# A change to a kernel

A Trainium2 kernel in Tile. Each change is traced through the code before it is run; then its result is given, and at the end why.

## The inputs

From the reference program:

~~~python
D_MODEL = 1024
BATCH = 1
SEQ = 1024
DEPTH = 1
N_META = 16
EPS = 1e-6
D_FF = 2816
CHUNK = 64
A_DK = 128
A_DV = 128
A_HEADS = D_MODEL // A_DV
A_CONV = 4
A_WK = A_HEADS * A_DK
A_WV = A_HEADS * A_DV
B_N = 64
B_HEADS = D_MODEL // B_N
B_W = B_HEADS * B_N
W_LORA = 64
AA_LORA = 64
G_LORA = 160
B_GN_EPS = B_N * 1e-5
B_COLS = 3 * B_W + W_LORA + AA_LORA + G_LORA
IN_SIZES = (A_WK, A_WK, A_WV, A_WV, A_HEADS, A_HEADS, B_COLS, D_MODEL, D_MODEL)
IN_TOTAL = sum(IN_SIZES)
kernel_name = "meta_macaron_deltanet_rwkv7_hybrid"
_drawn_inputs = setup_inputs
def setup_inputs(seed: int = 0) -> dict:
    key = jax.random.key(seed)
    ks = jax.random.split(key, 32)
    f32 = jnp.float32
    def nrm(k, shape, scale):
        return jax.random.normal(k, shape, f32) * scale
    def gain(k, shape):
        return 1.0 + 0.02 * jax.random.normal(k, shape, f32)
    dt = jnp.exp(jax.random.uniform(ks[8], (DEPTH, A_HEADS), f32, np.log(1e-3), np.log(1e-1)))
    return {
        "x": nrm(ks[0], (BATCH, SEQ, D_MODEL), 1.0),
        "meta_tokens": nrm(ks[1], (N_META, D_MODEL), 1.0),
        "ffn1_norm": gain(ks[2], (DEPTH, D_MODEL)),
        "ffn1_w_gu": nrm(ks[3], (DEPTH, D_MODEL, 2 * D_FF), D_MODEL ** -0.5),
        "ffn1_w_down": nrm(ks[4], (DEPTH, D_FF, D_MODEL), D_FF ** -0.5),
        "mix_norm": gain(ks[5], (DEPTH, D_MODEL)),
        "w_in": nrm(ks[6], (DEPTH, D_MODEL, IN_TOTAL), D_MODEL ** -0.5),
        "a_conv_w": nrm(ks[7], (DEPTH, A_CONV, 2 * A_WK + A_WV), A_CONV ** -0.5),
        "a_log_rate": jnp.log(jax.random.uniform(ks[9], (DEPTH, A_HEADS), f32, 1.0, 16.0)),
        "a_dt_bias": dt + jnp.log(-jnp.expm1(-dt)),
        "a_out_norm": gain(ks[10], (DEPTH, A_DV)),
        "b_shift_mu": jax.random.uniform(ks[11], (DEPTH, B_COLS), f32, 0.0, 1.0),
        "b_w0": jax.random.uniform(ks[12], (DEPTH, B_W), f32, -6.5, -1.5),
        "b_w_up": nrm(ks[13], (DEPTH, W_LORA, B_W), 0.5 * W_LORA ** -0.5),
        "b_a0": nrm(ks[14], (DEPTH, B_W), 0.1),
        "b_a_up": nrm(ks[15], (DEPTH, AA_LORA, B_W), AA_LORA ** -0.5),
        "b_g_up": nrm(ks[16], (DEPTH, G_LORA, B_W), G_LORA ** -0.5),
        "b_k_k": 0.85 + 0.05 * jax.random.normal(ks[17], (DEPTH, B_W), f32),
        "b_k_a": 1.0 + 0.05 * jax.random.normal(ks[18], (DEPTH, B_W), f32),
        "b_r_k": nrm(ks[19], (DEPTH, B_HEADS, B_N), 0.1),
        "b_ln_gain": gain(ks[20], (DEPTH, B_W)),
        "b_ln_bias": nrm(ks[21], (DEPTH, B_W), 0.02),
        "w_out": nrm(ks[22], (DEPTH, D_MODEL, D_MODEL), D_MODEL ** -0.5),
        "ffn2_norm": gain(ks[23], (DEPTH, D_MODEL)),
        "ffn2_w_gu": nrm(ks[24], (DEPTH, D_MODEL, 2 * D_FF), D_MODEL ** -0.5),
        "ffn2_w_down": nrm(ks[25], (DEPTH, D_FF, D_MODEL), D_FF ** -0.5),
        "final_norm": gain(ks[26], (D_MODEL,)),
    }
def setup_inputs(seed=0):
    import zlib
    import numpy as np
    out = dict(_drawn_inputs(seed))
    spreads = {}
    factors = {'ffn1_norm': 5.68,
     'mix_norm': 3.77,
     'a_out_norm': 30.28,
     'b_w_up': 8.0,
     'b_a0': 6.094,
     'b_k_k': 151.496,
     'b_k_a': 4.226,
     'b_ln_gain': 200.0,
     'b_ln_bias': 200.0,
     'ffn2_norm': 23.717,
     'final_norm': 22.074}
    for name, (base, spread) in spreads.items():
        noise = np.random.default_rng([zlib.crc32(name.encode()), seed]).standard_normal(out[name].shape)
        drawn = base * np.exp(spread * noise) if base else spread * noise
        out[name] = __import__('jax').numpy.asarray(drawn.astype(out[name].dtype))
    for name, factor in factors.items():
        out[name] = (out[name] * factor).astype(out[name].dtype)
    return out
~~~

## The kernel

This version passes the check below. Parts that the changes do not touch are left out, as marked.

~~~python
import math
from contextlib import ExitStack
import numpy as np
import concourse.bass as bass
import concourse.tile as tile
from concourse import mybir
F32 = mybir.dt.float32
F32R = mybir.dt.float32r
AF = mybir.ActivationFunctionType
ALU = mybir.AluOpType
P = 128
D = 1024
KD = D // P
NMETA = 16
SEQ = 1024
T = NMETA + SEQ
DFF = 2816
NF = DFF // P
GROUPS = [6, 6, 5, 5]
SEGS = [(0, 528, 16), (528, 512, 0)]
FULL = 512
CB = 64
NCB = FULL // CB
CA = 128
NCA = FULL // CA
NPAIR = NCB // 2
NBLK = 4 * (2 * NPAIR + NCA)
CDEC = math.exp(-0.5)
EPS = 1e-6
NJ = 8
WB = 2
AHEAD = 1
S1 = 3
HK = KD // 2
HF = NF // 2
NTMP = 8
PK = {}
# ... lines 38 to 43 left out
NPK = _c
CK = {}
# ... lines 46 to 50 left out
NCK = _c
NSB = CK["rsA"][0]
def shape_constants():
    c = np.zeros((P, NCK), np.float32)
    def put(name, a):
        o, w = CK[name]
        c[: a.shape[0], o : o + w] = a
    r = np.arange(P)
    put("ones", np.ones((P, P)))
    put("ident", np.eye(P))
    blk = (r[:, None] // 64 == r[None, :] // 64).astype(np.float32)
    put("bd", blk)
    put("cmat", np.eye(P) - blk / 64.0)
    i = r[:, None] % 64
    t = np.arange(64)[None, :]
    put("mB", np.concatenate([(i < t), (i <= t)], 1).astype(np.float32))
    put("mA", np.where(r[:, None] <= r[None, :], 0.0, -1e30))
    im = np.arange(64)[:, None] % 32
    put("mBm", (im < np.arange(16)[None, :]).astype(np.float32))
    rs = np.ones(528)
    rs[0] = 0
    rs[16::64] = 0
    put("rsB", np.tile(rs, (P, 1)))
# ... lines 74 to 76 left out
    put("rsA", np.tile(rs, (P, 1)))
# ... lines 78 to 85 left out
def build(tc, nc, a):
    ctx = ExitStack()
    with ctx:
        g = K()
        g.tc, g.nc, g.a = tc, nc, a
        nc.scalar.preload_act_table_set("natural_log_exp_and_others")
        const = ctx.enter_context(tc.tile_pool(name="const", bufs=1))
        wp = ctx.enter_context(tc.tile_pool(name="wp", bufs=2))
        dram = ctx.enter_context(tc.tile_pool(name="dram", bufs=1, space=bass.MemoryType.DRAM))
        g.mmctx = ctx.enter_context(ExitStack())
        main_banks(g, 2, 3, 8)
        g.const, g.wp, g.dram = const, wp, dram
        g.ck = const.tile([P, NSB], F32, name="ck")
        nc.gpsimd.dma_start(g.ck[:, :P], a["ck"][:, :P])
        g.pk = const.tile([P, NPK], F32, name="pk")
        nc.gpsimd.dma_start(g.pk, a["pk"])
        def pv(n):
            o, w = PK[n]
            return g.pk[:, o : o + w]
        nc.vector.tensor_scalar(pv("omu"), pv("mu"), -1.0, 1.0, op0=ALU.mult, op1=ALU.add)
        nc.vector.tensor_scalar(pv("oka"), pv("ka"), -1.0, 1.0, op0=ALU.mult, op1=ALU.add)
        for n in ("w0", "a0"):
            nc.vector.tensor_scalar(pv(n), pv(n), -1.0, None, op0=ALU.mult)
        g.C = lambda n: g.ck[:, CK[n][0] : CK[n][0] + CK[n][1]]
        g.V = lambda n, i=0: g.pk[:, PK[n][0] + i : PK[n][0] + i + 1]
        hdr = [dram.tile([KD, P, sn], F32, name=f"hdr{s}") for s, (_, sn, _) in enumerate(SEGS)]
        mdr = [dram.tile([NJ, P, FULL], F32, name=f"mdr{s}") for s in range(2)]
        g.hdr, g.mdr = hdr, mdr
        g.sdr = dram.tile([NJ, 2, P, P], F32, name="sdr")
        g.gdr = [dram.tile([NJ, FULL], F32, name=f"gdr{s}") for s in range(2)]
        g.rdr = dram.tile([P, FULL], F32, name="rdr")
        g.h2dr = dram.tile([KD, P, FULL], F32, name="h2dr")
        g.h3dr = dram.tile([KD, P, FULL], F32, name="h3dr")
        g.hid = dram.tile([NF, P, T], F32, name="hid")
        g.worder, g.wready, g.wfetched, g.wused = list(weight_order()), [], 0, 0
        ffn1(g)
        middle(g)
        ffn2(g)
def split(g, src, hi, lo):
    g.nc.scalar.activation(hi, src, AF.Copy)
    g.nc.vector.tensor_tensor(lo, src, hi.bitcast(F32), op=ALU.subtract)
LORA = (56, 57, 58)
USES = {"segment": LORA, "new_b": (48, 40, 32), "new_a": (8, 0, 16), "gates": (24, 59, 67)}
def schedule():
    last = 2 * NJ - 1
    yield "segment", 0
    for act in ("new_b", "new_a", "operands", "inverses"):
        yield act, 0
    for it in range(last + 1):
        if it == NJ - 1:
# ... lines 136 to 140 left out
        for act in order.split():
            if act == "segment":
                yield act, 1
            elif act[-1] == "+":
                yield act[:-1], it + 1
            else:
                yield act, it
REGULAR = "merge_blocks new_b+ new_a+ chains operands+ inverses+ gates finish"
SWITCH = "gates segment new_b+ new_a+ merge_blocks operands+ chains finish inverses+"
FINAL = "gates merge_blocks chains fill finish"
def weight_order():
    def down_order(n):
        f = 0
        for G in GROUPS:
            for _ in range(2 if f + G == NF else 1):
                for m in range(KD):
                    yield f"wdn{n}", (m, slice(None), slice(f, f + G)), G
            f += G
    def tiles(cts, j=0):
        for ct in cts:
            yield "win", (ct + j % NJ,), KD
    yield from down_order(1)
    for act, it in schedule():
        yield from tiles(USES.get(act, ()), 0 if act == "segment" else it)
    for _ in range(2):
        for m in range(KD):
            yield "wout", (m,), KD
    yield from down_order(2)
def fetchw(g):
    name, idx, kk = g.worder[g.wfetched]
    g.wfetched += 1
    raw = g.wp.tile([P, KD, P], F32, name="wraw", tag="wraw", bufs=2)
    g.nc.sync.dma_start(raw[:, :kk, :], g.a[name][idx])
    w = g.wp.tile([P, 2, KD, P], F32R, name="w", tag="w", bufs=WB)
    split(g, raw[:, :kk, :], w[:, 0, :kk, :], w[:, 1, :kk, :])
    g.wready.append((name, idx, w))
def loadw(g, name, *idx):
    while g.wfetched < min(g.wused + 1 + AHEAD, len(g.worder)):
        fetchw(g)
    g.wused += 1
    n, i, w = g.wready.pop(0)
    assert (n, i) == (name, idx)
    return w
def main_banks(g, w, n, banks=6):
    g.mmctx.close()
    g.mmw = w
    pool = lambda name, bufs: g.mmctx.enter_context(
        g.tc.tile_pool(name=name, bufs=bufs, space=bass.MemoryType.PSUM, reuse_waits="tile"))
    g.mm = pool("mm", n)
    g.mx = pool("mx", banks - n * w)
def mm_tile(g, name, n=512):
    t = g.mm.tile([P, 512 * g.mmw], F32, name=name, tag="mm")
    o = 512 - n // 2 if n > 512 else 0
    return t[:, o : o + n]
def mm3(g, ps, w, kk, rhs):
    n = 3 * kk
    i = 0
    for k in range(kk):
        hi, lo = rhs(k)
        for l, r in ((w[:, 0, k, :], hi), (w[:, 0, k, :], lo), (w[:, 1, k, :], hi)):
            g.nc.tensor.matmul(ps, lhsT=l, rhs=r, start=i == 0, stop=i == n - 1)
            i += 1
class Rms:
    def __init__(self, g, sq, n, add_on=None):
        self.g, self.sq, self.n, self.acc, self.k = g, sq, n, None, 0
        self.eng = add_on or g.nc.vector
    def square(self, src):
        t = self.sq()
        self.g.nc.scalar.activation(t[:, : self.n], src, AF.Square)
        return t
    def add(self, src):
        t = self.square(src)
        if self.acc is not None:
            nxt = self.sq()
            self.eng.tensor_tensor(nxt[:, : self.n], self.acc[:, : self.n], t[:, : self.n], op=ALU.add)
            t = nxt
        self.acc = t
    def finish(self, out, last=None):
        g, nc = self.g, self.g.nc
        ts = [self.acc] + ([] if last is None else [self.square(last)])
        for c0, cn in halves(self.n):
            ps = g.mx.tile([P, 512], F32, name="nps", tag="mx")
            for i, t in enumerate(ts):
                nc.tensor.matmul(ps[:, :cn], lhsT=g.C("ones"), rhs=t[:, c0 : c0 + cn],
                                 start=i == 0, stop=i == len(ts) - 1)
            o = out[:, c0 : c0 + cn]
            nc.scalar.activation(o, ps[:, :cn], AF.Ln, bias=g.V("eps"), scale=1.0 / D)
            nc.scalar.activation(o, o, AF.Exp, scale=-0.5)
def rstd(g, sp, src, n, on_pe):
    nc = g.nc
    rs = sp.tile([P, n], F32, name="nrs", tag="nrs", bufs=2)
    sq = lambda: sp.tile([P, n], F32, name="nsq", tag="nsq", bufs=3)
    if on_pe:
        ps = [g.mx.tile([P, 512], F32, name="nps", tag="mx")[:, :cn] for _, cn in halves(n)]
        for k in range(KD):
            t = sq()
            nc.scalar.activation(t, src(k), AF.Square)
            for p, (c0, cn) in zip(ps, halves(n)):
                nc.tensor.matmul(p, lhsT=g.C("ones"), rhs=t[:, c0 : c0 + cn], start=k == 0, stop=k == KD - 1)
# ... lines 240 to 243 left out
    else:
        r = Rms(g, sq, n, nc.gpsimd)
        for k in range(KD):
            r.add(src(k))
        r.finish(rs)
    return rs
def first_half(g, sp, hs, gname, n, b, on_pe):
    src = lambda k: hs[k][:, :n]
    rs = rstd(g, sp, src, n, on_pe)
    for k in range(KD):
        g.nc.vector.scalar_tensor_tensor(src(k), src(k), g.V(gname, k), rs, op0=ALU.mult, op1=ALU.mult)
        bk = b["21" if k >= HK else "11"][:, k % HK]
        split(g, src(k), bk[:, 0, :], bk[:, 1, :])
def second_half(g, sp, hs, gname, n, b, on_pe):
    nc = g.nc
    src = lambda k: hs[k][:, n : 2 * n]
    rs = rstd(g, sp, src, n, on_pe)
    def put(name, k, x):
        split(g, x, b[name][:, k, 0, :], b[name][:, k, 1, :])
    for k in range(HK):
        x11, x12, x22 = hs[k][:, :n], src(k), src(k + HK)
        for i, x in ((k, x12), (k + HK, x22)):
            nc.vector.scalar_tensor_tensor(x, x, g.V(gname, i), rs, op0=ALU.mult, op1=ALU.mult)
        nc.vector.tensor_tensor(x11, x12, x11, op=ALU.subtract)
        t3 = sp.tile([P, n], F32, name="t3", tag="nsq", bufs=3)
        nc.gpsimd.tensor_tensor(t3, x22, x12, op=ALU.subtract)
        nc.vector.tensor_tensor(x12, x22, x11, op=ALU.subtract)
        put("t2", k, x12)
        put("t3", k, t3)
    for k in range(HK):
        put("t1", k, hs[k][:, :n])
    for k in range(HK):
        x21 = hs[k + HK][:, :n]
        nc.gpsimd.tensor_tensor(x21, x21, src(k), op=ALU.subtract)
        put("t4", k, x21)
    for k in range(HK):
        put("22", k, src(k + HK))
def quarters(g, which, p, gu):
    nc = g.nc
    a = g.wp.tile([P, KD, P], F32, name="wraw", tag="wraw", bufs=2)
    nc.sync.dma_start(a, g.a[f"wgu{which}"][p, gu])
    c = g.wx.tile([P, KD, P], F32, name="wrx", tag="wrx")
    nc.sync.dma_start(c, g.a[f"wgu{which}"][p + HF, gu])
    w = {}
    def put(pool, tag, bufs, src, *names):
        t = pool.tile([P, 2, src.shape[1], P], F32R, name=tag, tag=tag, bufs=bufs)
        split(g, src, t[:, 0], t[:, 1])
        for i, n in enumerate(names):
            w[n] = t[:, :, i * HK : (i + 1) * HK]
    a11, a12, a21, a22 = a[:, :HK], a[:, HK:], c[:, :HK], c[:, HK:]
    yield w
    put(g.wp, "w", WB, a, "11", "12")
    yield
    put(g.wx, "w22", 2, a22, "22")
    nc.gpsimd.tensor_tensor(a22, a21, a22, op=ALU.add)
    nc.gpsimd.tensor_tensor(a21, a11, a21, op=ALU.subtract)
    nc.gpsimd.tensor_tensor(a11, a22, a11, op=ALU.subtract)
    nc.gpsimd.tensor_tensor(a12, a12, a11, op=ALU.subtract)
    yield
    put(g.wx, "w24", 1, a, "s2", "s4")
    yield
    put(g.wp, "w", WB, c, "s3", "s1")
    yield
def all_steps(q):
    w = next(q)
    for _ in q:
        pass
    return w
def gate_up(g, which, n, w, b):
    nc = g.nc
    def product(wn, bn):
        l, r = w[wn], b[bn]
        ps = mm_tile(g, "pg", n)
        for c0, cn in halves(n):
            i = 0
            for k in range(HK):
                for x, y in ((0, 0), (0, 1), (1, 0)):
                    nc.tensor.matmul(ps[:, c0 : c0 + cn], lhsT=l[:, x, k, :], rhs=r[:, k, y, c0 : c0 + cn],
                                     start=i == 0, stop=i == 3 * HK - 1)
                    i += 1
        return ps
    def add(o, x, y, eng=nc.vector):
        eng.tensor_tensor(o, x, y, op=ALU.add)
    with g.tc.tile_pool(name="gs", bufs=1, reuse_waits="tile") as sp:
        tile = lambda name: sp.tile([P, n], F32, name=name, tag="gs", bufs=10)
        for p in range(HF):
            for gu in range(2):
                step = lambda: None
                if (p, gu) == (HF - 1, 1):
                    fetchw(g)
                else:
                    q = quarters(g, which, *((p, 1) if gu == 0 else (p + 1, 0)))
                    nxt = next(q)
                    step = lambda: next(q)
                c11, c12, c21, c22 = c = [tile(x) for x in ("c11", "c12", "c21", "c22")]
                nc.scalar.activation(c11, product("11", "11"), AF.Copy)
                p2 = product("12", "21")
                step()
                add(c12, c11, product("s2", "t2"))
                add(c11, c11, p2)
                add(c21, c12, product("s3", "t3"))
                step()
                add(c12, c12, product("s4", "22"))
                p4 = product("22", "t4")
                step()
                p5 = product("s1", "t1")
                add(c22, c21, p5)
                add(c21, c21, p4)
                add(c12, c12, p5)
                step()
                if gu == 0:
                    gate = c
                    for x in c:
                        g.last_silu = nc.scalar.activation(x, x, AF.Silu)
                else:
                    for i, (x, y) in enumerate(zip(c, gate)):
                        nc.vector.tensor_tensor(x, x, y, op=ALU.mult)
                        nc.sync.dma_start(g.hid[p + HF * (i // 2)][:, i % 2 * n : (i % 2 + 1) * n], x)
                w = nxt
def down(g, sp, hs, which, chunks, hooks, bufs):
    nc = g.nc
    tot = sum(n for _, n in chunks)
    f0 = 0
    for G in GROUPS:
        hid = []
        for f in range(f0, f0 + G):
            raw = sp.tile([P, tot], F32, name="hr", tag="hr", bufs=2)
            nc.sync.dma_start(raw, g.hid[f][:, :tot])
            hd = sp.tile([P, 2, tot], F32R, name="hd", tag="hd", bufs=bufs)
            split(g, raw, hd[:, 0, :], hd[:, 1, :])
            hid.append(hd)
        last = f0 + G == NF
        if last:
            hooks.before_last()
        for ci, cs in enumerate([[c] for c in chunks] if last else [chunks]):
            for m in range(KD):
                wd = loadw(g, f"wdn{which}", m, slice(None), slice(f0, f0 + G))
                for t0, n in cs:
                    pd = mm_tile(g, "pd", n)
                    for c0, cn in halves(n):
                        sl = slice(t0 + c0, t0 + c0 + cn)
                        mm3(g, pd[:, c0 : c0 + cn], wd, G, lambda k: (hid[k][:, 0, sl], hid[k][:, 1, sl]))
                    hv = hs[m][:, t0 : t0 + n]
                    nc.vector.scalar_tensor_tensor(hv, pd, 0.5, hv, op0=ALU.mult, op1=ALU.add)
                if last:
                    hooks.after_block(ci, m)
        f0 += G
def ffn1(g):
    tc, nc = g.tc, g.nc
    n = T // 2
    with ExitStack() as ctx:
        g.wx = ctx.enter_context(tc.tile_pool(name="wx", bufs=1, reuse_waits="tile"))
        bp = ctx.enter_context(tc.tile_pool(name="f1b", bufs=1, side="right", reuse_waits="tile"))
        b = {x: bp.tile([P, HK, 2, n], F32R, name=f"b{x}") for x in ("22", "t4", "t1", "21", "t3", "t2", "11")}
        with tc.tile_pool(name="f1n", bufs=1, reuse_waits="tile") as sp:
            hs = [sp.tile([P, T], F32, name=f"h{k}") for k in range(KD)]
            for s in range(2):
                for k in range(KD):
                    sl = slice(s * n, (s + 1) * n)
                    (nc.sync if s or k % 2 else nc.scalar).dma_start(hs[k][:, sl], g.a["hT"][k][:, sl])
            w = all_steps(quarters(g, 1, 0, 0))
            nc.sync.dma_start(g.ck[:, P:], g.a["ck"][:, P:NSB])
            first_half(g, sp, hs, "g1", n, b, True)
            second_half(g, sp, hs, "g1", n, b, True)
        gate_up(g, 1, n, w, b)
    xctx = ExitStack()
    with tc.tile_pool(name="f1", bufs=1, reuse_waits="tile") as sp:
        hs = [sp.tile([P, T], F32, name=f"h{k}") for k in range(KD)]
        for k in range(KD):
            nc.scalar.dma_start(hs[k], g.a["hT"][k])
        hooks = K()
        def before_last():
            g.upctx = ExitStack()
            g.up = g.upctx.enter_context(tc.tile_pool(name="up", bufs=1, side="right", reuse_waits="tile"))
            g.un = xctx.enter_context(tc.tile_pool(name="un", bufs=1, side="right", reuse_waits="tile"))
            with tc.issue_after(g.last_silu.ins):
                nc.scalar.preload_act_table_set("natural_log_exp_and_others")
            hooks.rms = [Rms(g, lambda: g.un.tile([P, 528], F32, name="nsq", tag="nsq", bufs=4), n)
                         for _, n, _ in SEGS]
            hooks.todo = []
        def after_block(s, m):
            t0, n, _ = SEGS[s]
            r = hooks.rms[s]
            r.add(hs[m][:, t0 : t0 + n])
            nc.sync.dma_start(g.hdr[s][m], hs[m][:, t0 : t0 + n])
            if m == KD - 1:
                rs = g.un.tile([P, 528], F32, name="nrs", tag="nrs", bufs=2)
                r.finish(rs)
                if s == 0:
                    g.u = []
                    hooks.todo = [(k, rs) for k in range(KD)]
                else:
                    nc.sync.dma_start(g.rdr, rs[:, :n])
            if s == 1:
                k, rs = hooks.todo.pop(0)
                t = g.un.tile([P, 528], F32, name="nt", tag="nt", bufs=3)
                nc.vector.scalar_tensor_tensor(t, hs[k][:, :528], g.V("gm", k), rs, op0=ALU.mult, op1=ALU.mult)
                g.u.append(u_tile(g, t))
        hooks.before_last, hooks.after_block = before_last, after_block
        down(g, sp, hs, 1, [c[:2] for c in SEGS], hooks, 8)
        xctx.close()
def ffn2(g):
    tc, nc = g.tc, g.nc
    n = FULL
    main_banks(g, 1, 6, 8)
    with ExitStack() as ctx:
        g.wx = ctx.enter_context(tc.tile_pool(name="wx", bufs=1, reuse_waits="tile"))
        bp = ctx.enter_context(tc.tile_pool(name="f2b", bufs=1, reuse_waits="tile"))
        b = {x: bp.tile([P, HK, 2, n], F32R, name=f"b{x}") for x in ("11", "21")}
        with tc.tile_pool(name="f2n", bufs=1, reuse_waits="tile") as sp:
            hs = [sp.tile([P, SEQ], F32, name=f"hh{k}") for k in range(KD)]
            for s in range(2):
                for k in range(KD):
                    nc.sync.dma_start(hs[k][:, s * n : (s + 1) * n], g.hdr[1][k] if s else g.h2dr[k])
            first_half(g, sp, hs, "g2", n, b, True)
            for m, ho in wout(g, g.mg, lambda m: hs[m][:, n:]):
                nc.sync.dma_start(g.h3dr[m], ho)
            g.upctx.close()
            bp = ctx.enter_context(tc.tile_pool(name="f2c", bufs=1, side="right", reuse_waits="tile"))
            b.update({x: bp.tile([P, HK, 2, n], F32R, name=f"b{x}") for x in ("22", "t4", "t1", "t3", "t2")})
            w = all_steps(quarters(g, 2, 0, 0))
            second_half(g, sp, hs, "g2", n, b, False)
        gate_up(g, 2, n, w, b)
    with tc.tile_pool(name="f2", bufs=1, reuse_waits="tile") as sp:
        hs = [sp.tile([P, SEQ], F32, name=f"hh{k}") for k in range(KD)]
        for s in range(2):
            for k in range(KD):
                nc.scalar.dma_start(hs[k][:, s * n : (s + 1) * n], g.h3dr[k] if s else g.h2dr[k])
        hooks = K()
        hooks.before_last = lambda: None
        big = lambda name: sp.tile([P, 4, n], F32, name=name, tag="hd", bufs=8)
        def after_block(s, m):
            blk = lambda k: hs[k][:, s * n : (s + 1) * n]
            if m == 0:
                a = hooks.a = big("fa")
                it = iter(range(100))
                hooks.rms = Rms(g, lambda: a[:, next(it) % 3, :], n)
            if m < KD - 1:
                hooks.rms.add(blk(m))
                return
            rs = hooks.a[:, 3, :]
            hooks.rms.finish(rs, blk(m))
            o4 = [big("fo") for _ in range(s + 1)]
            for k in range(KD):
                o = o4[k // 4 % len(o4)][:, k % 4, :]
                if k % 3 == 2:
                    nc.scalar.activation(o, blk(k), AF.Identity, scale=g.V("gf", k))
# ... lines 491 to 496 left out
def middle(g):
    tc, nc = g.tc, g.nc
    g.mmctx.close()
    with ExitStack() as ctx:
        g.ch = ctx.enter_context(tc.tile_pool(name="ch", bufs=2, space=bass.MemoryType.PSUM, reuse_waits="tile"))
        ctx.callback(g.mmctx.close)
        ep = lambda name, bufs=1: ctx.enter_context(tc.tile_pool(name=name, bufs=bufs, reuse_waits="tile"))
# ... lines 504 to 506 left out
        g.carB = ms.tile([P, 27], F32, name="carB")
        g.carA = ms.tile([P, 24, 3], F32, name="carA")
        g.nrate = ms.tile([P, 1], F32, name="nrate")
        nc.scalar.activation(g.nrate[64:72], g.V("lr")[64:72], AF.Exp)
        nc.vector.tensor_scalar(g.nrate[64:72], g.nrate[64:72], -1.0, None, op0=ALU.mult)
        g.BKp = ms.tile([P, NCB // 2, 2, P], F32, name="BKp")
        nc.gpsimd.memset(g.BKp, 0.0)
        g.Yb = [ms.tile([P, 2 * NPAIR, CB], F32, name=f"Yb{i}") for i in range(2)]
        g.Ya = [ms.tile([P, NCA, CA], F32, name=f"Ya{i}") for i in range(2)]
        g.XA = ms.tile([CB, NCA, 2, 2, 16], F32, name="XA")
        g.Ub = ms.tile([115, 32, 32], F32, name="Ub")
        for t in (*g.Yb, *g.Ya, g.XA, g.Ub):
            nc.gpsimd.memset(t, 0.0)
        g.bkpm = ms.tile([P, 2, 64], F32, name="bkpm")
        nc.gpsimd.memset(g.bkpm, 0.0)
        g.bkm = ms.tile([P, 64], F32, name="bkm")
        nc.gpsimd.memset(g.bkm, 0.0)
        g.uvm = [ms.tile([64, P], F32, name=f"uvm{i}") for i in range(2)]
# ... lines 525 to 534 left out
def fill(g, q):
    nc = g.nc
    def add(m):
        ho = tmp_tile(g, "ho")[:, :FULL]
        nc.sync.dma_start(ho, g.hdr[0][m][:, SEGS[0][2] :])
        return ho
    for m, ho in wout(g, merged(g, 0, range(NJ)), add):
        nc.sync.dma_start(g.h2dr[m], ho)
    g.mg = merged(g, 1, range(NJ - 1))
def tmp_tile(g, name, w=528):
    return g.st.tile([P, w], F32, name=name, tag="tmp", bufs=NTMP)
def ch3(ap, c):
    return ap.rearrange("p (a b) -> p a b", b=c)
def segment(g, s):
    nc = g.nc
    t0, n, off = SEGS[s]
    if s:
# ... lines 552 to 554 left out
        for k in range(KD):
            hk = tmp_tile(g, "uh")
            nc.sync.dma_start(hk[:, :n], g.hdr[s][k])
            nc.vector.scalar_tensor_tensor(hk[:, :n], hk[:, :n], g.V("gm", k), rs[:, :n], op0=ALU.mult, op1=ALU.mult)
            g.u.append(u_tile(g, hk[:, :n]))
    main_banks(g, *((1, S1) if s else (2, 2)))
    c = g.seg = K()
    c.s, c.n, c.off, c.u = s, n, off, g.u
    lora(g, c)
def u_tile(g, src):
    uk = g.up.tile([P, 2, 528], F32R, name="uk", tag="uk", bufs=8)
    n = src.shape[-1]
    split(g, src, uk[:, 0, :n], uk[:, 1, :n])
    return uk
def merged(g, s, js):
    mg = []
    for j in js:
        mr = tmp_tile(g, "mr")
        g.nc.sync.dma_start(mr[:, :FULL], g.mdr[s][j])
        mg.append(u_tile(g, mr[:, :FULL]))
    return mg
def wout(g, mg, add):
    for m in range(KD):
        ho = add(m)
        w = loadw(g, "wout", m)
        ps = mm_tile(g, "pwo")
        mm3(g, ps, w, KD, lambda k: (mg[k][:, 0, :FULL], mg[k][:, 1, :FULL]))
        g.nc.vector.tensor_tensor(ho, ps, ho, op=ALU.add)
        yield m, ho
def proj(g, c, ct, full=False):
    w = loadw(g, "win", ct)
    lo, n = (c.off, FULL) if full else (0, c.n)
    ps = mm_tile(g, "pp", n)
    for c0, cn in halves(n):
        sl = slice(lo + c0, lo + c0 + cn)
        mm3(g, ps[:, c0 : c0 + cn], w, KD, lambda k: (c.u[k][:, 0, sl], c.u[k][:, 1, sl]))
    return ps
def shifted(g, c, ct, i, name, tag="tmp"):
    nc, n = g.nc, c.n
    ps = proj(g, c, ct)
    o = g.st.tile([P, 531], F32, name=name, tag=tag, bufs=NTMP if tag == "tmp" else 1)
# ... lines 596 to 604 left out
    return o
def sigm(nc, e, src, **kw):
    nc.scalar.activation(e, src, AF.Exp, **kw)
    nc.scalar.activation(e, e, AF.Ln, bias=1.0)
    nc.scalar.activation(e, e, AF.Exp, scale=-1.0)
def lora(g, c):
# ... lines 611 to 615 left out
    c.ws, c.as_ = [g.st.tile([P, 528], F32R, name=x, tag=x)[:, :n] for x in ("ws", "as")]
# ... lines 617 to 621 left out
    c.gd = g.st.tile([P, 2, FULL], F32R, name="gds", tag="gds")
# ... lines 623 to 631 left out
    nc.vector.tensor_tensor(m[sl, :n], m[sl, :n], x[sl, :n], op=ALU.add)
    nc.vector.tensor_scalar(m[sl, :n], m[sl, :n], g.nrate[sl], None, op0=ALU.mult)
    rs = tmp_tile(g, "rsA")[sl, :n]
    nc.sync.dma_start(rs, g.a["ck"][sl, NSB + 16 - off : NSB + 16 - off + n])
    nc.vector.tensor_tensor_scan(c3[sl, :n], rs, m[sl, :n], 0.0, op0=ALU.mult, op1=ALU.add)
    sigm(nc, c3[0:64, :n], c3[0:64, :n], scale=-1.0)
    c.g3 = g.st.tile([96, FULL], F32R, name="g3", tag="g3")
# ... lines 639 to 643 left out
    tk = g.st.tile([P, NCA, 24], F32, name="tk", tag="tk", bufs=2)
    ps = g.mx.tile([P, 512], F32, name="tkp", tag="mx")
# ... lines 646 to 649 left out
    nc.vector.tensor_copy(tk[:, :, 0:16], pv)
    nc.vector.tensor_scalar(tk[:, :, 16:24], pv[:, :, 0:8], -1.0, None, op0=ALU.mult)
    c.tk = tk
    if c.s == 0:
        tkm = g.st.tile([16, 24], F32, name="tkm", tag="tkm")
        ps = g.mx.tile([P, 512], F32, name="tkp2", tag="mx")
        nc.tensor.matmul(ps[:16, :16], lhsT=c3[:, 0:16], rhs=g.C("sel"), start=True, stop=True)
        nc.vector.tensor_copy(tkm[:, 0:16], ps[:16, :16])
        nc.vector.tensor_scalar(tkm[:, 16:24], ps[:16, 0:8], -1.0, None, op0=ALU.mult)
        c.tkm = tkm
        c.c3m = g.st.tile([72, 16], F32, name="c3m", tag="c3m")
        nc.vector.tensor_copy(c.c3m[64:72], c3[64:72, 0:16])
def halves(n):
    return [(0, n // 2), (n // 2, n // 2)] if n > 512 else [(0, n)]
def colsum_rsqrt(g, lhsT, sq, out, n, scale, eps, bias=None, pool="mx"):
    nc = g.nc
    for c0, cn in halves(n):
        ps = getattr(g, pool).tile([P, 512], F32, name="cs", tag=pool)
        nc.tensor.matmul(ps[:, :cn], lhsT=lhsT, rhs=sq[:, c0 : c0 + cn], start=True, stop=True)
        nc.scalar.activation(out[:, c0 : c0 + cn], ps[:, :cn], AF.Ln, bias=eps, scale=scale)
    if bias is None:
        nc.scalar.activation(out[:, :n], out[:, :n], AF.Exp, scale=-0.5)
    else:
        nc.scalar.activation(out[:, :n], out[:, :n], AF.Exp, scale=-0.5, bias=bias)
def new_b(g, it):
# ... lines 675 to 684 left out
    up = st.tile([P, 3, P], F32R, name="up", tag="up")
# ... lines 686 to 689 left out
    for c0, cn in halves(n):
        pw = g.mx.tile([P, 512], F32, name="pw", tag="mx")
# ... lines 692 to 695 left out
        pa = g.mx.tile([P, 512], F32, name="pa", tag="mx")
# ... lines 697 to 704 left out
    EN = sw
# ... lines 706 to 709 left out
    gam = q.gam = st.tile([P, NCB], F32, name="gam", tag="gam", bufs=2)
    nc.gpsimd.tensor_copy(gam.unsqueeze(2), ELx[:, :, CB : CB + 1])
    if meta:
        elm = q.elm = st.tile([P, 17], F32, name="elm", tag="elm", bufs=2)
# ... lines 714 to 716 left out
    UV = q.UV = st.tile([P, NCB, P], F32, name="UV", tag="UV", bufs=2)
    UVq = UV.rearrange("p (a q) m -> p a q m", q=2)
    k = shifted(g, c, 40 + j, 8 + j, "kB")
    ps = g.mx.tile([P, 512], F32, name="vbp", tag="mx")
# ... lines 721 to 726 left out
    if meta:
        ps = g.mx.tile([P, 512], F32, name="vbm", tag="mx")
# ... lines 729 to 739 left out
    BK = q.BK = st.tile([P, NPAIR, 4, CB], F32, name="BK", tag="BK")
# ... lines 741 to 743 left out
    AR = q.AR = st.tile([P, NCB, 2, CB], F32, name="AR", tag="AR", bufs=2)
    nc.vector.tensor_tensor(AR[:, :, 0, :], ch3(kkn[:, fs], CB), ELx[:, :, 0:CB], op=ALU.mult)
    if meta:
        arm = q.arm = st.tile([P, 16], F32, name="arm", tag="arm", bufs=2)
# ... lines 748 to 751 left out
    bv = q.bv = st.tile([P, FULL], F32, name="bv", tag="bv", bufs=2)
    nc.vector.scalar_tensor_tensor(bv, r[:, fs], V("rk", j), k[:, fs], op0=ALU.mult, op1=ALU.mult)
    ps = g.mx.tile([P, 512], F32, name="bon", tag="mx")
# ... lines 755 to 757 left out
def new_a(g, q):
# ... lines 759 to 761 left out
    kq = q.kq = st.tile([P, 2, 528], F32, name="kq", tag="kq", bufs=2)
    for wi, base in ((0, 8), (1, 0), (2, 16)):
# ... lines 764 to 781 left out
        if wi < 2:
            nc.scalar.activation(sg[:, :n], acc[:, :n], AF.Square)
            colsum_rsqrt(g, g.C("ones"), sg, sg, n, 1.0, V("eps"), bias=V("lnq") if wi == 1 else None)
            nc.vector.tensor_tensor(kq[:, wi, :n], acc[:, :n], sg[:, :n], op=ALU.mult)
    Va = q.Va = st.tile([P, NCA, P], F32, name="Va", tag="Va", bufs=2)
    ps = g.mx.tile([P, 512], F32, name="vap", tag="mx")
# ... lines 788 to 790 left out
    if meta:
        vkm = q.vkm = st.tile([16, 2, P], F32, name="vkm", tag="vkm", bufs=2)
        ps = g.mx.tile([P, 512], F32, name="vmp", tag="mx")
        nc.tensor.matmul(ps[:16, 0:P], lhsT=acc[:, 0:16], rhs=g.C("ident"), start=True, stop=True)
        nc.scalar.activation(vkm[:, 0, :], ps[:16, 0:P], AF.Copy)
def operands(g, q):
# ... lines 797 to 802 left out
    LT = q.LT = st.tile([P, 2, NPAIR, 2, P], F32, name="LT", tag="LT", bufs=2)
    for p in range(NPAIR):
# ... lines 805 to 807 left out
        ps = g.mx.tile([P, 512], F32, name="grb", tag="mx")
# ... lines 809 to 815 left out
    if meta:
        nc.vector.tensor_copy(g.bkpm[0:64, 0, :], g.bkm[0:64, :])
        nc.vector.tensor_copy(g.bkpm[64:128, 1, :], g.bkm[64:128, :])
        ps = g.mx.tile([P, 512], F32, name="gbm", tag="mx")
        for h in range(2):
            nc.tensor.matmul(ps[:64, h * 16 : h * 16 + 16], lhsT=g.bkpm[:, h, :], rhs=q.arm, start=True, stop=True)
        ltm = q.ltm = st.tile([64, 2, 16], F32, name="ltm", tag="ltm", bufs=2)
# ... lines 823 to 825 left out
    E = ch3(tmp("E", 512), CA)
    E2 = ch3(tmp("E2", 512), CA)
    kts = st.tile([P, NCA], F32, name="kts", tag="kts")
# ... lines 829 to 832 left out
    for i in range(NCA):
        nc.vector.scalar_tensor_tensor(E[:, i, :], gpv[:, i, :], c.tk[:, i, 8 + j : 9 + j], g.C("mA"),
                                       op0=ALU.subtract, op1=ALU.min)
    nc.scalar.activation(E, E, AF.Exp)
    nc.scalar.activation(eg, gp, AF.Exp)
    nc.vector.tensor_tensor(kts.unsqueeze(2), gpv[:, :, CA - 1 : CA], gcol, op=ALU.subtract)
    nc.scalar.activation(kts, kts, AF.Exp)
    egl = q.egl = st.tile([P, NCA], F32, name="egl", tag="egl", bufs=2)
    nc.gpsimd.tensor_copy(egl.unsqueeze(2), ch3(eg, CA)[:, :, CA - 1 : CA])
    nc.gpsimd.tensor_tensor(E2, E, c.tk[:, :, 16 + j : 17 + j].to_broadcast([P, NCA, CA]), op=ALU.mult)
    attn = q.attn = st.tile([P, NCA, CA], F32, name="attn", tag="attn", bufs=2)
    UA = q.UA = st.tile([P, NCA, CA], F32, name="UA", tag="UA", bufs=1)
    for b in range(2):
        ps = g.mx.tile([P, 512], F32, name="gra", tag="mx")
# ... lines 847 to 854 left out
    if meta:
        gm = g.mx.tile([P, 512], F32, name="gm", tag="mx")
        selh = g.C("ident")[64:72, 64 + j : 65 + j].to_broadcast([8, P])
        nc.tensor.matmul(gm[:16, :16], lhsT=selh[:, :16], rhs=c.c3m[64:72], start=True, stop=True)
        em = q.em = st.tile([16, 3, 16], F32, name="em", tag="em", bufs=2)
        gcm = c.tkm[:, 8 + j : 9 + j]
        nc.vector.tensor_scalar(em[:, 0, :], gm[:16, :16], gcm, None, op0=ALU.subtract)
        nc.vector.tensor_tensor(em[:, 0, :], em[:, 0, :], g.C("mA")[:16, :16], op=ALU.min)
        nc.vector.tensor_scalar(em[:, 1, 0:1], gm[:16, 15:16], gcm, None, op0=ALU.subtract)
        nc.scalar.activation(em[:, 1, 0:1], em[:, 1, 0:1], AF.Exp)
        nc.scalar.activation(em[:, 0, :], em[:, 0, :], AF.Exp)
        gm2 = g.mx.tile([P, 512], F32, name="gm2", tag="mx")
        nc.tensor.matmul(gm2[:16, :16], lhsT=kq[:, 0, 0:16], rhs=kq[:, 0, 0:16], start=True, stop=True)
        nc.vector.tensor_tensor(em[:, 0, :], em[:, 0, :], gm2[:16, :16], op=ALU.mult)
        nc.vector.tensor_scalar(em[:, 2, :], em[:, 0, :], c.tkm[:, 16 + j : 17 + j], None, op0=ALU.mult)
    inverse_inputs(g, q)
    BKt = q.BKt = st.tile([P, NCB, P], F32, name="BKt", tag="BKt", bufs=2)
    for b in range(2):
        ps = g.mx.tile([P, 512], F32, name="bkt", tag="mx")
# ... lines 874 to 876 left out
    if meta:
        btm = q.btm = st.tile([64, P], F32, name="btm", tag="btm")
        ps = g.mx.tile([P, 512], F32, name="btp", tag="mx")
        nc.tensor.matmul(ps[:64, 0:P], lhsT=g.bkm, rhs=g.C("ident"), start=True, stop=True)
        nc.scalar.activation(btm, ps[:64, 0:P], AF.Copy)
    ktl = q.ktl = st.tile([P, NCA, P], F32, name="ktl", tag="ktl", bufs=2)
    ps = g.mx.tile([P, 512], F32, name="ktp", tag="mx")
    for i in range(NCA):
        nc.tensor.transpose(ps[:, i * P : (i + 1) * P], kq[:, 0, off + i * CA : off + (i + 1) * CA], g.C("ident"))
    nc.vector.tensor_tensor(ktl, ch3(ps, P), kts.unsqueeze(2).to_broadcast([P, NCA, P]), op=ALU.mult)
    if meta:
        vkm = q.vkm
        ps = g.mx.tile([P, 512], F32, name="vmp", tag="mx")
# ... lines 890 to 892 left out
    SA = q.SA = st.tile([P, P], F32, name="SA", tag="SA", bufs=2)
    SB = q.SB = st.tile([P, P], F32, name="SB", tag="SB", bufs=2)
# ... lines 895 to 899 left out
def inverse_inputs(g, q):
    nc = g.nc
    scr = g.dram.tile([NBLK, 32, 32], F32, name="scr", tag="scr", bufs=2)
# ... lines 903 to 910 left out
    if q.s == 0:
        scm = g.dram.tile([3, 16, 16], F32, name="scm", tag="scm", bufs=2)
# ... lines 913 to 918 left out
def inverses(g, q):
    nc, st = g.nc, g.st
    meta = q.s == 0
    U = g.Ub
# ... lines 923 to 925 left out
    scX = g.dram.tile([NBLK, 32, 2, 16], F32, name="scX", tag="scX", bufs=2)
    scY = g.dram.tile([NBLK + 3, 16, 2, 32], F32, name="scY", tag="scY", bufs=2)
    X = st.tile([115, 32, 16], F32, name="Xb", tag="Xb")
    Yt = st.tile([115, 16, 32], F32, name="Yt", tag="Yt")
    tmb = st.tile([115, 144], F32, name="tb", tag="tb")
# ... lines 931 to 946 left out
    Xc = q.Xc = st.tile([P, 12, 2, 16], F32, name="Xc", tag="Xc")
# ... lines 948 to 955 left out
    if meta:
        ym = q.ym = st.tile([48, 3, 16], F32, name="ym", tag="ym")
# ... lines 958 to 960 left out
def merge_blocks(g, q):
# ... lines 962 to 965 left out
    T1 = st.tile([P, 12, 32], F32, name="T1", tag="T1")
    nat = lambda ap: ap.rearrange("p r c -> p c r")
    ps = g.ch.tile([P, 512], F32, name="iv1", tag="ch")
# ... lines 969 to 979 left out
    ps2 = g.ch.tile([P, 512], F32, name="iv2", tag="ch")
# ... lines 981 to 992 left out
    ps3 = g.ch.tile([P, 512], F32, name="iv3", tag="ch")
    T64 = st.tile([P, NCA, 64], F32, name="T64", tag="T1")
# ... lines 995 to 998 left out
    ps4 = g.ch.tile([P, 512], F32, name="iv4", tag="ch")
# ... lines 1000 to 1003 left out
def chains(g, q):
# ... lines 1005 to 1007 left out
    S, SB = q.SA, q.SB
# ... lines 1009 to 1012 left out
    pt = lambda name: g.ch.tile([P, 512], F32, name=name, tag="ch")
    if meta:
# ... lines 1015 to 1018 left out
        rhm = st.tile([48, P], F32, name="rhm", tag="rhB", bufs=1)
# ... lines 1020 to 1027 left out
        for h in range(2):
            nc.vector.tensor_scalar(SB[hs(h), hs(h)], ps[hs(h), :64], q.elm[hs(h), 16:17], None, op0=ALU.mult)
        ps = pt("am1")
        nc.tensor.matmul(ps[:16, :P], lhsT=ym[0:16, 2, :], rhs=q.vkm[:, 0, :], start=True, stop=True)
        vnm = st.tile([16, P], F32, name="vnm", tag="rhA", bufs=1)
# ... lines 1033 to 1037 left out
    yb = q.yb = st.tile([P, FULL], F32, name="yb", tag="yb")
    def chunk_a(i):
# ... lines 1040 to 1042 left out
        rh = st.tile([P, P], F32, name="rhA", tag="rhA", bufs=1)
# ... lines 1044 to 1046 left out
        vn = st.tile([P, P], F32, name="vn", tag="vn", bufs=2)
# ... lines 1048 to 1055 left out
    def chunk_b(i):
# ... lines 1057 to 1062 left out
        rh = st.tile([P, P], F32, name="rhB", tag="rhB", bufs=1)
# ... lines 1064 to 1076 left out
        sg = st.tile([P, P], F32, name="sgam", tag="sgam", bufs=1)
        nc.gpsimd.tensor_scalar(sg, SB, gam, None, op0=ALU.mult)
        for h in range(2):
            nc.vector.scalar_tensor_tensor(SB[hs(h), hs(h)], p3[hs(h), :64], gam[hs(h)], sg[hs(h), hs(h)],
# ... lines 1081 to 1089 left out
def gates(g, q):
# ... lines 1091 to 1093 left out
    up = st.tile([P, 3, P], F32R, name="ug", tag="ug")
# ... lines 1095 to 1099 left out
    zg = q.zg = st.tile([P, FULL], F32, name="zg", tag="zg")
# ... lines 1101 to 1103 left out
    gs = st.tile([P, FULL], F32, name="gs", tag="ro")
# ... lines 1105 to 1107 left out
    gg = q.gg = st.tile([P, FULL], F32, name="gg", tag="gg")
# ... lines 1109 to 1114 left out
def finish(g, q):
# ... lines 1116 to 1118 left out
    ro = st.tile([P, FULL], F32, name="ro", tag="ro")
    nc.scalar.activation(sq, oa, AF.Square)
    colsum_rsqrt(g, g.C("ones"), sq, ro, FULL, 1.0 / P, V("eps"), pool="ch")
    nc.vector.tensor_tensor(oa, oa, ro, op=ALU.mult)
    nc.vector.scalar_tensor_tensor(oa, oa, V("aog"), zg, op0=ALU.mult, op1=ALU.mult)
    sq = q.BKt[:, 0:4, :].rearrange("p c m -> p (c m)")
    rg = st.tile([P, FULL], F32, name="rg", tag="ro")
    nc.scalar.activation(sq, yb, AF.Square)
    colsum_rsqrt(g, g.C("bd"), sq, rg, FULL, 1.0 / 64, V("gneps"), pool="ch")
    nc.vector.scalar_tensor_tensor(yb, yb, V("lng", j), rg, op0=ALU.mult, op1=ALU.mult)
    nc.vector.scalar_tensor_tensor(yb, yb, V("lnb", j), q.bv, op0=ALU.add, op1=ALU.add)
# ... lines 1130 to 1133 left out
    else:
        g.mg.append(u_tile(g, yb))
ACTIONS = {"new_a": new_a, "operands": operands, "inverses": inverses, "merge_blocks": merge_blocks, "chains": chains,
           "gates": gates, "finish": finish, "fill": fill}
def layout(inp):
    f = lambda n: np.asarray(inp[n])
    A = np.ascontiguousarray
    out = {}
    h = np.concatenate([f("meta_tokens"), f("x")[0]], 0)
    out["hT"] = A(h.T).reshape(KD, P, T)
    def gu(w):
        return A(w.reshape(KD, P, 2, NF, P).transpose(3, 2, 1, 0, 4))
    def down(w):
        return A(w.reshape(NF, P, KD, P).transpose(2, 1, 0, 3))
    out["wgu1"], out["wdn1"] = gu(f("ffn1_w_gu")[0]), down(f("ffn1_w_down")[0])
    out["wgu2"], out["wdn2"] = gu(f("ffn2_w_gu")[0]), down(f("ffn2_w_down")[0])
    w = f("w_in")[0]
    z = lambda n: np.zeros((D, n), w.dtype)
    q, be, al, B, ga, gb = np.split(w, [4096, 4104, 4112, 7472, 8496], axis=1)
# ... lines 1153 to 1155 left out
    wu, au, gup = f("b_w_up")[0], f("b_a_up")[0], f("b_g_up")[0]
    t = lambda m: m.reshape(m.shape[0], NJ, P).transpose(1, 0, 2)
    dup = lambda m: np.concatenate([m, m], 0)
    out["upwa"] = A(np.stack([t(dup(wu)), t(dup(au))], 2))
    g3 = np.concatenate([gup[P:]] * 3 + [np.zeros_like(gup[P:])], 0)
    out["upg"] = A(np.stack([t(gup[:P]), t(g3)], 2))
    pk = np.zeros((P, NPK), np.float32)
    def put(name, v, w=None):
        o, ww = PK[name]
        v = np.asarray(v)
        pk[: v.shape[0], o : o + ww] = v
    col = lambda v: np.asarray(v).reshape(-1, P).T
    put("g1", col(f("ffn1_norm")[0]))
# ... lines 1169 to 1196 left out
def kernel(**inputs):
    import concourse.bacc as _bacc
    import concourse.tile as _tile
    from concourse.bass_utils import run_bass_kernel_spmd as _run
    nc = _bacc.Bacc("TRN2", target_bir_lowering=False, num_devices=1)
    arrays = layout(inputs)
    a = {k: nc.dram_tensor(f"in_{k}", v.shape, mybir.dt.from_np(v.dtype), kind="ExternalInput").ap()
         for k, v in arrays.items()}
    a["out"] = nc.dram_tensor("out_0_dram", (KD, P, SEQ), F32, kind="ExternalOutput").ap()
    with _tile.TileContext(nc) as tc:
        build(tc, nc, a)
    r = _run(nc, [{f"in_{k}": v for k, v in arrays.items()}], core_ids=[0])
# ... lines 1209 to 1211 left out
~~~

## The check

Each version is built for the chip and then run in the instruction-level simulator with its race detector on. The run must end, and the outputs must be finite and agree with the reference within bounds. A version can fail by a data race, a semaphore race, a deadlock, NaN or inf, wrong values, a read of memory that it has not written, or a refusal by the build. The simulator fills memory that was never written with NaN and refuses most reads of bytes that still belong to an earlier tile. Tile gives a tile its slot at its first write; tiles of one tag take their slots in the order in which the code first writes them, while other ready work may be reordered; a deadlock over slots is found when the kernel is built. The race detector takes semaphore waits and drains, with what follows from them, as order. Queue order serves between TensorE's matmuls and transposes, except in the row-tile case below; on another engine it does not order a compute instruction's write after an earlier compute instruction's read, whatever the distance. It also counts as data races, when nothing orders them, two engines on one PSUM bank and 32-partition quadrant, reads included; two matmuls from different row tiles of one tiling mode into one bank and quadrant; and two Pool instructions in which different Q7 cores both read or both write the same 16 partitions, the cores being counted from each operand's start partition. A wait on an engine's compute instruction covers its earlier compute instructions. Most reads of SBUF or PSUM bytes last written under another tensor's name are refused, padding included.

## Change 1, to the kernel above

~~~diff
--- before.py
+++ after.py
@@ -285,25 +285,29 @@
     c = g.wx.tile([P, KD, P], F32, name="wrx", tag="wrx")
     nc.sync.dma_start(c, g.a[f"wgu{which}"][p + HF, gu])
     w = {}
-    def put(pool, tag, bufs, src, *names):
-        t = pool.tile([P, 2, src.shape[1], P], F32R, name=tag, tag=tag, bufs=bufs)
+    def put(i, src, *names):
+        t = g.wq[i][:, :, : src.shape[1], :]
         split(g, src, t[:, 0], t[:, 1])
         for i, n in enumerate(names):
             w[n] = t[:, :, i * HK : (i + 1) * HK]
     a11, a12, a21, a22 = a[:, :HK], a[:, HK:], c[:, :HK], c[:, HK:]
     yield w
-    put(g.wp, "w", WB, a, "11", "12")
+    put(0, a, "11", "12")
     yield
-    put(g.wx, "w22", 2, a22, "22")
+    put(2 + gu, a22, "22")
     nc.gpsimd.tensor_tensor(a22, a21, a22, op=ALU.add)
     nc.gpsimd.tensor_tensor(a21, a11, a21, op=ALU.subtract)
     nc.gpsimd.tensor_tensor(a11, a22, a11, op=ALU.subtract)
     nc.gpsimd.tensor_tensor(a12, a12, a11, op=ALU.subtract)
     yield
-    put(g.wx, "w24", 1, a, "s2", "s4")
+    put(4, a, "s2", "s4")
     yield
-    put(g.wp, "w", WB, c, "s3", "s1")
+    put(1, c, "s3", "s1")
     yield
+def weight_tiles(g):
+    new = lambda pool, name, k: pool.tile([P, 2, k, P], F32R, name=name, tag=name)
+    g.wq = [g.wp.tile([P, 2, KD, P], F32R, name="w", tag="w", bufs=WB) for _ in range(2)]
+    g.wq += [new(g.wx, "w22", HK), new(g.wx, "w22b", HK), new(g.wx, "w24", KD)]
 def all_steps(q):
     w = next(q)
     for _ in q:
@@ -353,8 +357,9 @@
                 step()
                 if gu == 0:
                     gate = c
+                    g.silus = []
                     for x in c:
-                        g.last_silu = nc.scalar.activation(x, x, AF.Silu)
+                        g.silus.append(nc.scalar.activation(x, x, AF.Silu))
                 else:
                     for i, (x, y) in enumerate(zip(c, gate)):
                         nc.vector.tensor_tensor(x, x, y, op=ALU.mult)
@@ -401,6 +406,7 @@
                 for k in range(KD):
                     sl = slice(s * n, (s + 1) * n)
                     (nc.sync if s or k % 2 else nc.scalar).dma_start(hs[k][:, sl], g.a["hT"][k][:, sl])
+            weight_tiles(g)
             w = all_steps(quarters(g, 1, 0, 0))
             nc.sync.dma_start(g.ck[:, P:], g.a["ck"][:, P:NSB])
             first_half(g, sp, hs, "g1", n, b, True)
@@ -416,7 +422,9 @@
             g.upctx = ExitStack()
             g.up = g.upctx.enter_context(tc.tile_pool(name="up", bufs=1, side="right", reuse_waits="tile"))
             g.un = xctx.enter_context(tc.tile_pool(name="un", bufs=1, side="right", reuse_waits="tile"))
-            with tc.issue_after(g.last_silu.ins):
+            with ExitStack() as after:
+                for x in g.silus:
+                    after.enter_context(tc.issue_after(x.ins))
                 nc.scalar.preload_act_table_set("natural_log_exp_and_others")
             hooks.rms = [Rms(g, lambda: g.un.tile([P, 528], F32, name="nsq", tag="nsq", bufs=4), n)
                          for _, n, _ in SEGS]
@@ -461,6 +469,7 @@
             g.upctx.close()
             bp = ctx.enter_context(tc.tile_pool(name="f2c", bufs=1, side="right", reuse_waits="tile"))
             b.update({x: bp.tile([P, HK, 2, n], F32R, name=f"b{x}") for x in ("22", "t4", "t1", "t3", "t2")})
+            weight_tiles(g)
             w = all_steps(quarters(g, 2, 0, 0))
             second_half(g, sp, hs, "g2", n, b, False)
         gate_up(g, 2, n, w, b)
~~~

### Trace

1. Hunks in order.
   - `quarters`: `put` no longer allocates. It slices `g.wq[i]`, with i = 0, 2 + gu, 4, 1 for "11"/"12", "22", "s2"/"s4" and "s3"/"s1".
   - `weight_tiles`: allocates `wq[0]`, `wq[1]` under tag "w" of `g.wp` (bufs=WB=2), and `w22`, `w22b`, `w24` in `g.wx` (bufs 1 each).
   - `gate_up`: `g.silus` lists the four Silu instructions of a `gu == 0` turn in place of `g.last_silu`.
   - `ffn1`: `weight_tiles(g)` stands before `all_steps(quarters(g, 1, 0, 0))`.
   - `before_last` in ffn1: four nested `issue_after` contexts surround the table preload.
   - `ffn2`: `weight_tiles(g)` stands before `all_steps(quarters(g, 2, 0, 0))`, after the `wout` loop.

2. Shapes and space. `a` has shape[1] = 8, so `t` is [P,2,8,P]. `a22` has 4, so `t` is [P,2,4,P] out of `w22` or `w22b`, which were made with k = HK = 4. `w[n]` slices 4 k-blocks as before. `w22` was 2 slots of 2\*4\*128\*4 = 4096 bytes and is now two tags of 4096 bytes. `w24` stays at 8192 bytes and "w" at 2 slots of 8192. No growth. In `put` the name `i` is reused by `enumerate`, but only after `t` is taken. The operands of `split` keep their engine, dtype and memory.

3. Does a rewrite of a persistent tile come before the current turn's reads in the code? Turn (0, 0): quarter (0, 1) is begun by `nxt = next(q)`.
   - `product("11")` and `product("12")` come before the first `step()`, which writes `wq[0]`.
   - `s2`, `s3` come before the second step, which writes `wq[3]` (gu = 1 of the prepared quarter). The current "22" is in `wq[2]`, so `product("22", "t4")` after that step still reads quarter (0, 0).
   - `s4` also comes before the second step, so the third step's write of `wq[4]` follows both of its readers.
   - `p5 = product("s1", "t1")` precedes the fourth step, which writes `wq[1]`.
   Turn (0, 1) prepares (1, 0) and writes `wq[2]` while reading `wq[3]`. A middle turn such as (5, 0) repeats the pattern. The last turn (10, 1) has an empty `step`. Every WAR is in code order on a tracked tile, and Tile emits the waits. Values are right.

4. The preload. `g.silus = []` is reset at each `gu == 0`, so after ffn1's gate_up it holds the four of p = 10. All are ScalarE instructions traced earlier, so nested NoSync edges to them make no cycle. That closes.

5. Tag "w" in ffn1. Before gate_up nothing has been fetched: `g.wready, g.wfetched, g.wused` begin as [], 0, 0. `wq[0]` and `wq[1]` take the two slots. In turn (10, 1) `fetchw(g)` writes a third "w" tile, D. It needs a release, and `wq[0]` is free once `product("12")` of that turn has run. The split of D stands before those products in the code, but the products need nothing from D. Their results are evacuated by c11's Copy and by adds that may be scheduled ahead. The old code needed the same: its "11"/"12" tile was also read after that fetch. The next fetch, from `loadw` in `down`, takes `wq[1]`'s slot after `s1`. No cycle in ffn1.

6. Tag "w" in ffn2: how many "w" tiles are live when `weight_tiles(g)` runs there? The preceding loop is `for m, ho in wout(g, g.mg, ...)`, with one `loadw(g, "wout", m)` per m. `loadw` does `while g.wfetched < min(g.wused + 1 + AHEAD, len(g.worder))` with AHEAD = 1. Let L be the index in `worder` of the last "wout" entry (m = 7 of the second round).
   - m = 0: index L-7 is used and L-6 is fetched ahead.
   - m = 3: L-4 is used and L-3 is fetched.
   - m = 7: wused = L, so fetching runs until wfetched = L + 2. Index L+1 is fetched.
   After "wout", `weight_order` does `yield from down_order(2)`, so L+1 is `("wdn2", (0, :, 0:6))`. `fetchw` splits it into a "w" tile at once. Call it D0. It waits in `g.wready` for the first `loadw` of `down(g, sp, hs, 2, ...)`, which stands after `gate_up(g, 2, n, w, b)`.

7. Slot count in ffn2. Tag "w" has 2 slots. D0 is first written before `wq[0]` in code order, so it has a slot before `wq[0]` does. `wq[0]` takes the other slot once the m = 7 wout weights are read. `wq[1]` is first written by `put(1, c, "s3", "s1")` in `all_steps`, and it needs a third slot or a release.

8. Could D0 be released first? Its readers are the matmuls of `down` for m = 0, which contract over `hid` f = 0..5. Those are loaded from `g.hid[f]`, and `hid[0]` is written in gate_up's turn (0, 1) from the c's. c21 is `add(c21, c12, product("s3", "t3"))`, which reads `wq[1]`. So D0's release waits on `wq[1]`'s first write, and that write waits on a slot.

9. Could `wq[0]` be released first? The release depends on all accessors, the last being `product("12")` of turn (10, 1), with 21 rewrites before it. Each rewrite takes its data from `a` of a new quarter, "wraw" with 2 slots. The first quarter's `c` sits in `wrx`, a tag of bufs 1, and its last reader is `put(1, c, ...)`, which is stuck. Hence the second quarter's `wrx` DMA cannot run. Its `a21 - a22` work therefore cannot run, and its "wraw" is never released, so quarter three or four cannot load. Independently, `product("s3", "t3")` of turn (0, 0) cannot run. `wq[0]` cannot reach its last reader. Both slots are closed on a cycle.

10. How did the earlier version avoid this with D0 also held? Its tiles were new per quarter. "11"/"12" took the free slot and was released after `product("12")` of the same turn. "s3"/"s1" then took that slot and released it after `product("s1")`, then the next "11"/"12" followed. One slot served all in turn, so two slots with one held sufficed. The change gives both tiles a lifetime over the whole gate_up, so three tiles are live at once. This resolves the count against WB = 2.

11. Could left-out lines of ffn2 (491 to 496) matter? They are after gate_up, and cannot use D0 earlier. The left-out part of `schedule` moves only earlier weights; the assert in `loadw` forces "wout" and then "wdn2" order.

12. Weighing. Values, shapes, WAR order and the ffn1 slots close. The ffn2 slot cycle (D0, `wq[0]`, `wq[1]` over two slots) holds on every schedule, since reordering frees no slot, and it would be found while the kernel is built, before any simulation. The forecast is a deadlock over the slots of tag "w".

Verdict before the run: it deadlocks (chance of passing: 4 in 100).

### Result

The version deadlocked.

~~~text
DeadlockException: Deadlock detected!
Tile wrx_25500 (needed by I-25501, InstDMACopy from kernel.py::286) is waiting for a slot of tag 'wrx' (without tag= or offset=, a tile's tag is its name) of pool 'wx' (bufs=1); all of that tag's slots are held by wrx_25377.
Tile w_25371 (needed by I-25389, InstActivation from kernel.py::125) is waiting for a slot of tag 'w' (without tag= or offset=, a tile's tag is its name) of pool 'wp' (bufs=2); all of that tag's slots are held by w_25331, w_25370.
Tile wraw_25748 (needed by I-25749, InstDMACopy from kernel.py::284) is waiting for a slot of tag 'wraw' (without tag= or offset=, a tile's tag is its name) of pool 'wp' (bufs=2); all of that tag's slots are held by wraw_25498, wraw_25621.
If the tiles on a line above must be live at the same time, raise bufs= for their tag or give some of them another tag.
  line 1215, in kernel: with _tile.TileContext(nc) as tc:
~~~

## Trying a fix

Steps 6 to 9 found this fault: w_25371 is `wq[1]`, w_25370 is `wq[0]`, and w_25331 is D0, fetched at the last "wout". The waits of wrx_25500 and wraw_25748 follow. `loadw` must withhold "wdn2" until `down` or the last turn's `fetchw(g)`.

~~~diff
--- before.py
+++ after.py
@@ -176,5 +176,6 @@
     g.wready.append((name, idx, w))
 def loadw(g, name, *idx):
-    while g.wfetched < min(g.wused + 1 + AHEAD, len(g.worder)):
+    end = len(g.worder) if name == "wdn2" else [x[0] for x in g.worder].index("wdn2")
+    while g.wfetched < min(g.wused + 1 + AHEAD, end):
         fetchw(g)
     g.wused += 1
~~~

At the last "wout" the bound equals the count already fetched, so both "w" slots pass to `wq[0]` and `wq[1]`. Turn (10, 1) fetches the first "wdn2" weight into the slot of `wq[0]`, and `down` fetches the next, exactly as in ffn1, which the scheduler got past. The order in `worder` and its assert stay intact, and no space is added. The remaining risk is a second fault in ffn2 or a hazard that only simulation shows. Chance of passing: 87 in 100.

The patched version passed the check.

The pass confirms that a "wdn2" bound in `loadw` ends the slot cycle and that no second fault showed in the check; the patched version was not run on a chip. The patch cures the fault for the check. It gives up the first "wdn2" weight's early load and split across `second_half` and most of `gate_up`; the second "wdn2" weight, which the fetch in turn (10, 1) used to load, is now fetched by the first `loadw` of `down`. Raising `WB` to 3 is another place to mend; it was not tried, and its space is unproven.

## Why change 1 failed

The deciding rule is Tile's slot rule, which the message also shows: a tile gets its slot at its first write, and where all slots of its tag are held, that write waits until a holder's last access is done. The starting kernel fetched the same weight ahead, but its per-quarter tiles took turns in the one free slot.

On a chip. The build stops while the instructions are being ordered, so no program exists and nothing reaches a chip.

The trace in hindsight. The forecast was right. Steps 6 and 7 decided it: `wfetched = L + 2` and D0 holding one of two slots recount correctly, and the patched version, which changes only that fetch, passed.

Step 3 is false in "`s4` also comes before the second step": `product("s4", "22")` stands after the second `step()` and before the third. The write of `wq[4]` in the third step still follows both of its readers, so the step's conclusion stands.

Step 8 is false in its path: it reaches `hid[0]` through "c21 is `add(c21, c12, product("s3", "t3"))`". `g.hid[p + HF * (i // 2)]` sends c21 to `hid[11]`; `hid[0]` receives c11 and c12. The dependence on `wq[1]` comes through `add(c12, c12, p5)`, with `p5` from "s1".

Step 9 is false in "`a21 - a22`": the code adds `a21` and `a22`, then subtracts `a21` from `a11`. Its open "quarter three or four" is likely the fourth, since the two slots of "wraw" are likely held for the second and third.

To carry over. When per-iteration tiles become tiles that live through a whole phase, count against `bufs` also every other tile of that tag that holds a slot and whose last reader needs the phase's results, such as a weight fetched ahead for the step after the phase. A tile whose readers need nothing from the phase can still give its slot back.
